# A change to a kernel

A Trainium2 kernel in Tile. Each change is traced through the code before it is run; then its result is given, and at the end why.

## The inputs

From the reference program:

~~~python
D_MODEL = 1024
BATCH = 1
SEQ = 512
DEPTH = 1
DEC_BATCH = 8
DEC_SEQ = 4
PAST_LEN = 256
PAGE_SIZE = 128
D_CONV = 512
CONV_WIDTH = 3
N_HEADS = 8
HEAD_DIM = 64
D_ATTN = N_HEADS * HEAD_DIM
Q_BLOCK = 128
N_GROUPS = 4
EXPERTS_PER_GROUP = 4
N_EXPERTS = N_GROUPS * EXPERTS_PER_GROUP
TOP_K = 2
D_EXPERT = 512
LN_EPS = 1e-5
DEEPNORM_ALPHA = (2 * DEPTH) ** 0.25
DEEPNORM_BETA = (8 * DEPTH) ** -0.25
N_IN = 3 * D_CONV + 3 * D_ATTN + N_HEADS + 2 * D_MODEL
SPLIT_POINTS = (D_CONV, 2 * D_CONV, 3 * D_CONV,
                3 * D_CONV + D_ATTN, 3 * D_CONV + 2 * D_ATTN, 3 * D_CONV + 3 * D_ATTN,
                3 * D_CONV + 3 * D_ATTN + N_HEADS, 3 * D_CONV + 3 * D_ATTN + N_HEADS + D_MODEL)
kernel_name = 'hybrid_conv_fox_hmoe_decode_step'
_drawn_inputs = setup_inputs
def setup_inputs(seed: int = 0) -> dict:
    key = jax.random.key(seed)
    ks = jax.random.split(key, 24)
    n_pages = PAST_LEN // PAGE_SIZE
    n_used = DEC_BATCH * n_pages
    n_pool = n_used + (n_used + 3) // 4
    f32 = jnp.float32
    nrm = lambda k, shape, s: jax.random.normal(k, shape, f32) * s
    page_table = jax.random.permutation(ks[0], n_pool)[:n_used].reshape(DEC_BATCH, n_pages).astype(jnp.int32)
    return {
        'x_prompt': nrm(ks[1], (BATCH, SEQ, D_MODEL), 1.0),
        'x_sample': nrm(ks[2], (DEC_BATCH, DEC_SEQ, D_MODEL), 1.0),
        'cache_k': nrm(ks[3], (DEPTH, n_pool, PAGE_SIZE, N_HEADS, HEAD_DIM), 1.0),
        'cache_v': nrm(ks[4], (DEPTH, n_pool, PAGE_SIZE, N_HEADS, HEAD_DIM), 1.0),
        'cache_logf': jax.nn.log_sigmoid(3.0 + nrm(ks[5], (DEPTH, n_pool, PAGE_SIZE, N_HEADS), 1.0)),
        'state_conv': nrm(ks[6], (DEPTH, DEC_BATCH, CONV_WIDTH - 1, D_CONV), 0.5),
        'page_table': page_table,
        'w_in': nrm(ks[7], (DEPTH, D_MODEL, N_IN), D_MODEL ** -0.5),
        'b_f': 3.0 + nrm(ks[8], (DEPTH, N_HEADS), 0.5),
        'conv_w': nrm(ks[9], (DEPTH, CONV_WIDTH, D_CONV), 0.5),
        'w_conv_out': nrm(ks[10], (DEPTH, D_CONV, D_MODEL), D_CONV ** -0.5),
        'w_attn_out': nrm(ks[11], (DEPTH, D_ATTN, D_MODEL), D_ATTN ** -0.5),
        'w_o': nrm(ks[12], (DEPTH, D_MODEL, D_MODEL), DEEPNORM_BETA * D_MODEL ** -0.5),
        'ln1_g': 1.0 + nrm(ks[13], (DEPTH, D_MODEL), 0.05),
        'ln1_b': nrm(ks[14], (DEPTH, D_MODEL), 0.02),
        'w_group': nrm(ks[15], (DEPTH, D_MODEL, N_GROUPS), D_MODEL ** -0.5),
        'w_router': nrm(ks[16], (DEPTH, D_MODEL, N_EXPERTS), D_MODEL ** -0.5),
        'w1': nrm(ks[17], (DEPTH, N_EXPERTS, D_MODEL, D_EXPERT), D_MODEL ** -0.5),
        'w3': nrm(ks[18], (DEPTH, N_EXPERTS, D_MODEL, D_EXPERT), D_MODEL ** -0.5),
        'w2': nrm(ks[19], (DEPTH, N_EXPERTS, D_EXPERT, D_MODEL), DEEPNORM_BETA * D_EXPERT ** -0.5),
        'ln2_g': 1.0 + nrm(ks[20], (DEPTH, D_MODEL), 0.05),
        'ln2_b': nrm(ks[21], (DEPTH, D_MODEL), 0.02),
    }
def setup_inputs(seed=0):
    import zlib
    import numpy as np
    out = dict(_drawn_inputs(seed))
    spreads = {}
    factors = {'cache_logf': 4.753, 'ln2_b': 2.755}
    for name, (base, spread) in spreads.items():
        noise = np.random.default_rng([zlib.crc32(name.encode()), seed]).standard_normal(out[name].shape)
        drawn = base * np.exp(spread * noise) if base else spread * noise
        out[name] = __import__('jax').numpy.asarray(drawn.astype(out[name].dtype))
    for name, factor in factors.items():
        out[name] = (out[name] * factor).astype(out[name].dtype)
    return out
~~~

## The kernel

This version passes the check below. Parts that the changes do not touch are left out, as marked.

~~~python
from contextlib import ExitStack
import concourse.bass as bass
import concourse.tile as tile
from concourse import mybir
from concourse._compat import with_exitstack
from concourse.masks import make_identity
import concourse._compat as _compat
def _quiet(msg, *args, **kwargs):
    kwargs.pop("level", None)
_compat.warn_once_per_call_stack = _quiet
_compat.log.warn_once_per_call_stack = _quiet
F32 = mybir.dt.float32
F32R = mybir.dt.float32r
BF = mybir.dt.bfloat16
F16 = mybir.dt.float16
I32 = mybir.dt.int32
AF = mybir.ActivationFunctionType
ALU = mybir.AluOpType
AX = mybir.AxisListType.X
PSUM = bass.MemoryType.PSUM
D = 1024
NPR = 512
NSM = 32
T = NPR + NSM
HT = T // 2
NT = 5
NH = 8
HD = 64
PG = 128
NE = 16
NG = 4
EG = 4
NR = NG + NE
DE = 512
EPS = 1e-5
ALPHA = 2.0 ** 0.25
CAP = 96
BIG = 1.0e30
FAR = 1024.0
NRB = 2
NPRE = 6
UN0 = 2
SB = 3
NE0 = 2
TAIL = """add01 mean0- square0- add11 mean1- square1- add20 add21 mean2- square2- inverse0- factor0p norm_pool0-
# ... lines 46 to 48 left out
WB = 4
KC = 2
ORDER = (4, 0, 1, 2, 3)
RING = ["pre"] * NPRE + ["rawb"] * NRB + ["raw"] * 2 + ["half"] * 6
LAG = 2
MID = 4
FIRST = (1, 2, 3, 0, 4)
WARM = 8
HOLDO = 1
WS = 1
XF = 3
QK0 = 5
QK1 = 4
WX = 1
WU = 1
XW = 3
CW = 3
X1Q = "gggaa"
ACQ = "gggaa"
AQ0 = 3
PE0 = 2
P0 = 1000
PM = 2
ZPE = (3, 4)
AHEAD = 5
THR0 = 16
YB = 2
NXG = 3
VW = 260
LATE = (15, 16, 17)
ACTU = (13, 14)
C_XC, C_BG, C_CG, C_Q, C_K, C_V, C_FG, C_GA, C_GB = 0, 512, 1024, 1536, 2048, 2560, 3072, 3080, 4104
@with_exitstack
def layer_kernel(ctx: ExitStack, tc: tile.TileContext, i_, o_):
# ... lines 83 to 88 left out
    cf_rows = i_["cache_logf"].rearrange("l n p h -> (l n) (p h)")
    n_rows = ck_rows.shape[0]
    n_pool = cf_rows.shape[0]
    st_rows = i_["state_conv"].rearrange("l n r c -> (l n r) c")
    ptab = i_["page_table"]
# ... lines 94 to 112 left out
    def rows_of(t):
        return 128 if t < 4 else NSM
    x1d = tc.dram_tile([T, D], F32, name="x1d")
    acc = tc.dram_tile([T, D], F32, name="acc")
    cdr = tc.dram_tile([NH, NPR], F32, name="cdr")
    const = ctx.enter_context(tc.tile_pool(name="const", bufs=1))
    base_p = ctx.enter_context(tc.tile_pool(name="basep", bufs=1))
    psum = ctx.enter_context(tc.tile_pool(name="psum", bufs=1, space=PSUM))
    ph1 = ExitStack()
    p1 = ph1.enter_context(tc.tile_pool(name="p1", bufs=1))
    pha = ExitStack()
    pa = pha.enter_context(tc.tile_pool(name="pa", bufs=1, side="right"))
    def half(name, shape, dt=F32):
        return base_p.tile(shape, dt, name=name, tag="half", bufs=6)
    def halves_of(name, shape, dt=F32):
        return [half(f"{name}{a}", shape, dt) for a in range(2)]
    def ps_mm(name):
        return psum.tile([128, 2, 512], F32, name=name, tag="mm", bufs=2)
    def ps_s(name):
        return psum.tile([128, 512], F32, name=name, tag="s", bufs=2)
    def ps_t(name):
        return psum.tile([128, 4, 128], F32, name=name, tag="t", bufs=1)
    def ps_o(name):
        return psum.tile([128, 4, 128], F32, name=name, tag="o", bufs=1)
    def split(src, shape, name, eng=None):
        h = base_p.tile(shape, F32R, name=name + "h", tag="wh", bufs=WB)
        l = base_p.tile(shape, F32R, name=name + "l", tag="wl", bufs=WB)
        nc.scalar.activation(h, src, AF.Copy)
        (eng or nc.vector).tensor_sub(l, src, h.bitcast(F32))
        return h, l
    def mm3(out, ah, al, bh, bl, first, last):
        mm(out, al, bh, start=first, stop=False)
        mm(out, ah, bl, start=False, stop=False)
        return mm(out, ah, bh, start=False, stop=last)
    onesb = const.tile([128, 128], BF, name="onesb")
    nc.vector.memset(onesb, 1.0)
    wake = ps_s("wake")
    for a in range(WARM):
        mm(wake, onesb, onesb.unsqueeze(1).to_broadcast([128, 4, 128]), start=True, stop=True)
    ident = const.tile([128, 128], F32, name="ident")
    make_identity(nc, ident)
    def f8(name, dt=F32, shape=None):
        return p1.tile(shape or [128, 4, T], dt, name=name, tag="f8", bufs=5)
    def raw_tile(name, w=256):
        return base_p.tile([128, 8, w], F32, name=name, tag="raw", bufs=2)
    def raw_in(c0, name, w=256):
        r = raw_tile(name, w)
        raw_ins.append(nc.sync.dma_start(r, w_in[:, :, c0:c0 + w]))
        return r
    raw_ins = []
    xa = [f8(f"xa{a}", shape=[128, 2, D]) for a in range(3)]
    def x_in(t):
        n = rows_of(t)
        nc.sync.dma_start(xa[t // 2][:n, t % 2], x_p[t * 128:(t + 1) * 128, :] if t < 4 else x_s)
    x_in(0)
    rv = [raw_tile("wv0", VW)]
    for a in range(2):
        nc.sync.dma_start(rv[0][:, 4 * a:4 * a + 4], w_in[:, 4 * a:4 * a + 4, C_V:C_V + VW])
    x_in(1)
    x_in(2)
    x_in(3)
    x_in(4)
    rv.append(raw_in(C_V + VW, "wv1", VW))
    bfb = pa.tile([128, NH], F32, name="bfb")
    nc.gpsimd.dma_start(bfb, i_["b_f"].to_broadcast([128, NH]))
    cw = p1.tile([128, 3, 4], F32, name="cw")
    nc.gpsimd.dma_start(cw, i_["conv_w"].rearrange("l j (f p) -> p (l j) f", p=128),
                        allow_slow_non_contiguous=True)
    st_sb = p1.tile([16, 512], F32, name="st_sb", tag="stsb")
    nc.gpsimd.dma_start(st_sb, st_rows)
    ptb = pa.tile([128, 16], I32, name="ptb")
    nc.gpsimd.dma_start(ptb, ptab.rearrange("n j -> (n j)").unsqueeze(0).to_broadcast([128, 16]))
    pt16 = pa.tile([16, 1], I32, name="pt16")
    for j in range(2):
        nc.gpsimd.dma_start(pt16[8 * j:8 * j + 8, :], ptab[:, j:j + 1])
    wrr = const.tile([128, 8, NR], F32, name="wrr")
    nc.gpsimd.dma_start(wrr[:, :, :NG], w_g)
    nc.gpsimd.dma_start(wrr[:, :, NG:], w_r)
    gb = const.tile([128, 2, 8], F32, name="gb")
# ... lines 192 to 196 left out
    def x_feat(t):
        n = rows_of(t)
        cs = slice(t * 128, t * 128 + n)
        pm = [ps_t("xT"), ps_o("xT")]
        for k in range(8):
            nc.tensor.transpose(pm[k // 4][:, k % 4, :n], xa[t // 2][:n, t % 2, k * 128:(k + 1) * 128], ident[:n, :n])
        done = [nc.scalar.activation(xth[a][:, :, cs], pm[a][:, :, :n], AF.Copy) for a in range(2)]
        done += [nc.vector.tensor_sub(xtl[a][:, :, cs], pm[a][:, :, :n], xth[a][:, :, cs].bitcast(F32))
                 for a in range(2)]
        if t == NT - 1:
            for a in range(2):
                nc.vector.tensor_copy(smp[:, 4 * a:4 * a + 4], pm[a][:, :, :n])
        return done
    smp = pa.tile([128, 8, NSM], F32, name="smp")
    sel = const.tile([128, NSM], F32, name="sel")
    halves = [(0, slice(0, HT)), (1, slice(HT, T))]
    def sample_rows(name, smp, w_of, n, part):
        pm = ps_mm(name)
        for i in range(2):
            for c in range(4):
                k = 2 * c + i
                mm(pm[32 * c:32 * c + 32, 0, :n], smp[:, k], w_of(k), start=i == 0, stop=i == 1,
                   skip_group_check=True)
        nc.scalar.activation(part[:, :n], pm[:, 0, :n], AF.Copy)
        mm(pm[:NSM, 1, :n], sel, part[:, :n], start=True, stop=True)
        return pm[:NSM, 1, :n]
    v = pa.tile([128, NT, 512], F32, name="v")
    zf = pa.tile([128, NT, NH], F32, name="zf")
    nc.gpsimd.memset(zf[:, 4], 0.0)
    xs = [x_feat(0)]
    x0 = xs[0]
    nc.vector.tensor_reduce(sel, ident.rearrange("p (c j) -> p j c", c=4), axis=AX, op=ALU.add)
    for un in range(2):
        hl = []
        for a in (0, 3, 6):
            with ExitStack() as st:
                if un or a:
                    for i in x0[1::2]:
                        st.enter_context(tc.issue_after(i.ins))
                hl.append(split(rv[un][:, a:min(a + 3, 8)], [128, min(3, 8 - a), VW], "wv"))
        def w_of(k):
            return hl[k // 3][0][:, k % 3], hl[k // 3][1][:, k % 3]
        for t in (range(NT) if un == 0 else (4, 0, 1, 2, 3)):
            n = rows_of(t)
            if un == 0 and t + 1 < NT and t:
                xs.append(x_feat(t + 1))
                x0 = xs[min(t + 1, XW)]
            if t < 4:
                pm = ps_mm("pv")
                ts = slice(t * 128, t * 128 + n)
                for k in range(8):
                    if (un, t, k) == (0, 0, XF):
                        xs.append(x_feat(1))
                        x0 = xs[min(1, XW)]
                    mm3(pm[:n, 0, :VW], xth[k // 4][:, k % 4, ts], xtl[k // 4][:, k % 4, ts], *w_of(k), k == 0, k == 7)
                pv = pm[:n, 0, :VW]
            else:
                part = pa.tile([128, VW], F32, name="vpart", tag="at_t", bufs=2)
                pv = sample_rows("pvs", smp, lambda k: rv[un][:, k], VW, part)
            if un == 0:
                nc.scalar.activation(v[:n, t, :VW], pv, AF.Copy)
            else:
                nc.scalar.activation(v[:n, t, VW:], pv[:, :512 - VW], AF.Copy)
                nc.vector.tensor_add(zf[:n, t], pv[:, 512 - VW:], bfb[:n])
    nc.gpsimd.dma_start(vp_o.rearrange("(t p) c -> p t c", p=128), v[:, :4])
    nc.gpsimd.dma_start(vs_o, v[:NSM, 4])
    zz = zf.rearrange("p t h -> p (t h)")
    lft = pa.tile([128, NT, NH], F32, name="lft")
    def fs(name):
        return pa.tile([128, NT * NH], F32, name=name)
    az, ez, u, lu = fs("az"), fs("ez"), fs("uz"), fs("lu")
    nc.scalar.activation(az, zz, AF.Abs)
    nc.scalar.activation(ez, az, AF.Exp, scale=-1.0)
    nc.vector.tensor_scalar(u, ez, 1.0, None, op0=ALU.add)
    ln_done = nc.scalar.activation(lu, u, AF.Ln)
    wtab = const.tile([128, 1], F32, name="wtab")
    if WX:
        with tc.issue_after(ln_done.ins):
            nc.scalar.activation(wtab, az[:, 0:1], AF.Exp, scale=0.0)
    nc.vector.tensor_scalar(lu, lu, 1e-30, None, op0=ALU.add)
    nc.vector.tensor_scalar(u, u, 1.0, 1e-30, op0=ALU.subtract, op1=ALU.add)
    nc.vector.reciprocal(u, u)
    nc.vector.tensor_mul(lu, lu, u)
    nc.vector.tensor_mul(lu, lu, ez)
    nc.vector.scalar_tensor_tensor(lft.rearrange("p t h -> p (t h)"), zz, 0.0, lu, op0=ALU.min, op1=ALU.subtract)
    nc.gpsimd.dma_start(fp_o.rearrange("(t p) h -> p t h", p=128), lft[:, :4])
    nc.gpsimd.dma_start(fs_o, lft[:NSM, 4])
    held = ExitStack()
    held.enter_context(tc.issue_after(xs[CW][-1].ins))
    identb = const.tile([128, 128], BF, name="identb")
    nc.vector.tensor_copy(identb, ident)
    ones = pa.tile([128, 288], F32, name="ones")
    nc.gpsimd.memset(ones, 1.0)
    upto = pa.tile([128, 128], F32, name="upto")
    nc.gpsimd.affine_select(upto, ones[:, :128], pattern=[[1, 128]], compare_op=ALU.is_ge, fill=0.0,
                            base=0, channel_multiplier=-1)
    upto4 = pa.tile([NSM, NSM], F32, name="upto4")
    nc.gpsimd.affine_select(upto4.rearrange("p (n q) -> p n q", q=4),
                            upto[:NSM, :NSM].rearrange("p (n q) -> p n q", q=4), pattern=[[-4, 8], [0, 4]],
                            compare_op=ALU.is_ge, fill=0.0, base=0, channel_multiplier=1)
    cmask = pa.tile([128, 128], BF, name="cmask")
# ... lines 298 to 300 left out
    later = pa.tile([128, 128], F32, name="later")
    nc.gpsimd.affine_select(later, ones[:, :128], pattern=[[-1, 128]], compare_op=ALU.is_gt, fill=0.0,
                            base=0, channel_multiplier=1)
    before = const.tile([128, 128], BF, name="before")
    nc.gpsimd.affine_select(before, ones[:, :128], pattern=[[1, 128]], compare_op=ALU.is_gt, fill=0.0,
                            base=0, channel_multiplier=-1)
    rsel = pa.tile([NH, 4, NH, 4], F32, name="rsel")
# ... lines 308 to 310 left out
    prow = const.tile([128, 1], I32, name="prow")
    nc.gpsimd.iota(prow, pattern=[[0, 1]], base=0, channel_multiplier=1)
    pcol = const.tile([128, 1], F32, name="pcol")
    nc.vector.tensor_copy(pcol, prow)
    slot = const.tile([128, CAP], BF, name="slot")
    nc.gpsimd.iota(slot, pattern=[[1, CAP]], base=1, channel_multiplier=0,
                   allow_small_or_imprecise_dtypes=True)
    rn = pa.tile([128, 2], F32, name="rn")
    rni = pa.tile([128, 2], I32, name="rni")
# ... lines 320 to 322 left out
    coln = p1.tile([128, 2, 8, 4], F32, name="coln", tag="trc", bufs=2)
# ... lines 324 to 327 left out
    smask = pa.tile([128, 2, 32], BF, name="smask")
    for g in range(2):
        a = p1.tile([128, 32], F32, name="sma", tag="tra", bufs=2)
        b = p1.tile([128, 32], F32, name="smb", tag="trb", bufs=2)
        nc.vector.tensor_scalar(a, coln[:, 0].rearrange("p a b -> p (a b)"), -4.0 * g, rn[:, 0:1],
                                op0=ALU.add, op1=ALU.is_equal)
        nc.vector.tensor_scalar(b, coln[:, 1].rearrange("p a b -> p (a b)"), rn[:, 1:2], None,
                                op0=ALU.is_le)
        nc.vector.tensor_mul(a, a, b)
        nc.vector.tensor_scalar(smask[:, g], a, 1.0, BIG, op0=ALU.subtract, op1=ALU.mult)
    pgi = pa.tile([128, 16], I32, name="pgi")
# ... lines 339 to 341 left out
    def page(rows, x, slot_):
        nc.gpsimd.indirect_dma_start(out=pages[slot_ // 4][:, slot_ % 4], out_offset=None, in_=rows,
                                     in_offset=bass.IndirectOffsetOnAxis(ap=pgi[:, x:x + 1], axis=0))
    for x in range(8):
        page(ck_rows, x, x)
    def proj_steps(wh, wl, box, name="pj"):
        pm = ps_mm(name)
        for hf, cs in halves:
            for k in range(8):
                mm3(pm[:, hf, :HT], wh[:, k], wl[:, k], xth[k // 4][:, k % 4, cs], xtl[k // 4][:, k % 4, cs], k == 0, k == 7)
                if k == 3:
                    yield
            if hf == 0:
                yield
        box.append(pm[:, :, :HT])
    def proj(wh, wl):
        box = []
        for _ in proj_steps(wh, wl, box):
            pass
        return box[0]
    def h2(ap):
        return ap.rearrange("p (a b) -> p a b", a=2)
    def cols(raw, c, name):
        return split(raw[:, :, c * 128:(c + 1) * 128], [128, 8, 128], name)
    qT, kT = f8("qT"), f8("kT")
    def qk_steps(un):
        raws = [raw_in(c0 + 256 * un, "wqk") for c0 in (C_Q, C_K)]
        for c in range(2):
            for dst, raw, sc in ((qT, raws[0], HD ** -0.5), (kT, raws[1], 1.0)):
                box = []
                yield from proj_steps(*cols(raw, c, "wqk"), box)
                nc.scalar.activation(h2(dst[:, 2 * un + c]), box[0], AF.Copy, scale=sc)
                yield
    stT = p1.tile([128, 4, 16], F32, name="stT")
    ych, ycl = f8("ych", F32R), f8("ycl", F32R)
    ctl = p1.tile([128, 4, 2 + 16], F32, name="ctl")
    def conv_steps():
        for un in range(2):
            rc = raw_in(C_CG + 256 * un, "wcg")
            rx = raw_in(C_XC + 256 * un, "wxc")
            rb = None
            vs = []
            for c in range(2):
                f = 2 * un + c
                box = []
                yield from proj_steps(*cols(rc, c, "wcg"), box)
                cg = p1.tile([128, T], F32, name="cg", tag="tra", bufs=2)
                nc.scalar.activation(h2(cg), box[0], AF.Copy)
                yield
                box = []
                yield from proj_steps(*cols(rx, c, "wxc"), box)
                pm = box[0]
                U = p1.tile([128, 2 + NPR + 48], F32, name="U", tag="trb", bufs=2)
# ... lines 395 to 401 left out
                V = p1.tile([128, T], F32, name="V", tag="trc", bufs=2)
                Vs = V[:, NPR:].rearrange("p (n q) -> p n q", q=4)
                nc.vector.tensor_scalar(V[:, :NPR], U[:, 0:NPR], cw[:, 0, f:f + 1], None, op0=ALU.mult)
                nc.vector.tensor_scalar(Vs, Us[:, :, 0:4], cw[:, 0, f:f + 1], None, op0=ALU.mult)
                for j in (1, 2):
                    nc.vector.scalar_tensor_tensor(V[:, :NPR], U[:, j:j + NPR], cw[:, j, f:f + 1], V[:, :NPR],
# ... lines 408 to 411 left out
                nc.vector.tensor_copy(ctl[:, f, 2:].rearrange("p (n r) -> p n r", r=2), Us[:, :, 4:6])
                vs.append(V)
                yield
            rb = raw_in(C_BG + 256 * un, "wbg")
            for c in range(2):
                f = 2 * un + c
                box = []
                yield from proj_steps(*cols(rb, c, "wbg"), box)
                V = vs[c]
                nc.vector.tensor_mul(h2(V), h2(V), box[0])
                nc.scalar.activation(ych[:, f], V, AF.Copy)
                nc.vector.tensor_sub(ycl[:, f], V, ych[:, f].bitcast(F32))
                yield
    def run(gen, n=10 ** 9):
        for _ in range(n):
            if next(gen, run) is run:
                return
# ... lines 429 to 437 left out
    cq = pa.tile([128, 4, NH], F32, name="cq")
    nc.vector.tensor_copy(cq.rearrange("p t h -> p (t h)"), cpv[:, :32])
    esb = pa.tile([NH, NSM], F32, name="esb")
# ... lines 441 to 444 left out
    nege = pa.tile([NH, NSM], F32, name="nege")
    nc.vector.tensor_scalar(nege, esb, -1.0, None, op0=ALU.mult)
    run(first_qk, QK1)
    sps = ps_o("sps")
    for f in range(4):
        nc.tensor.transpose(sps[:, f, :16], st_sb[:, f * 128:(f + 1) * 128], ident[:16, :16])
    nc.vector.tensor_copy(stT, sps[:, :, :16])
    cqT = ps_t("cqT")
    for t in range(4):
        nc.tensor.transpose(cqT[:NH, t], cq[:, t], ident)
    cc = p1.tile([NH, NPR], F32, name="cc", tag="stsb")
    nc.vector.tensor_copy(cc, cqT[:NH].rearrange("p a b -> p (a b)"))
    nc.gpsimd.dma_start(cdr, cc)
    run(first_qk)
    def later_steps():
        yield from qk_steps(1)
        yield from conv_steps()
    rest = later_steps()
    OT = f8("OT")
    ckbs = {}
    qks = {}
    def scores(pr, i):
        if i == 0:
            ckbs[pr] = pa.tile([128, 2, NPR], F32, name="ckb", tag="ckb", bufs=2)
            for hh in range(2):
                nc.gpsimd.dma_start(ckbs[pr][:, hh], cdr[2 * pr + hh:2 * pr + hh + 1, :].to_broadcast([128, NPR]))
        if i == 1:
            h_ = base_p.tile([128, 2, NPR], F32R, name="qkh", tag="wh", bufs=WB)
            l_ = base_p.tile([128, 2, NPR], F32R, name="qkl", tag="wl", bufs=WB)
            for a, src in enumerate((qT, kT)):
                nc.scalar.activation(h_[:, a], src[:, pr, :NPR], AF.Copy)
                nc.vector.tensor_sub(l_[:, a], src[:, pr, :NPR], h_[:, a].bitcast(F32))
            qks[pr] = (h_, l_)
        n = 128 * (i + 1)
        nm = pa.tile([128, 3, 2], F32, name="nm", tag="nm", bufs=4)
        out = []
        for hh in range(2):
            rs = slice(64 * hh, 64 * hh + 64)
            S = ps_s("S")
            if i == 0:
                mm(S[:, :n], qT[rs, pr, :n], kT[rs, pr, :n], start=True, stop=False, skip_group_check=True)
            else:
                h_, l_ = qks[pr]
                a, b = (slice(i * 128, n), slice(0, n))
# ... lines 489 to 493 left out
            tt = pa.tile([128, 512], F32, name="at_t", tag="at_t", bufs=2)
            nc.vector.scalar_tensor_tensor(tt[:, :n], S[:, :n], cq[:, i, h:h + 1], ckbs[pr][:, hh, :n],
                                           op0=ALU.add, op1=ALU.subtract)
            nc.vector.tensor_reduce(nm[:, 0, hh:hh + 1], tt[:, :n], axis=AX, op=ALU.max, negate=True)
            pp = pa.tile([128, 512], F32, name="at_p", tag="at_p", bufs=4)
            nc.scalar.activation(pp[:, :n], tt[:, :n], AF.Exp, bias=nm[:, 0, hh:hh + 1],
                                 accum_out=nm[:, 1, hh:hh + 1])
            out.append(pp)
        nc.vector.reciprocal(nm[:, 2], nm[:, 1])
        for hh in range(2):
            nc.vector.tensor_scalar(out[hh][:, :n], out[hh][:, :n], nm[:, 2, hh:hh + 1], None, op0=ALU.mult)
        return out
    def weights_t(i, pp):
        ptp = ps_mm("ptp")
        for hh in range(2):
            for j in range(i + 1):
                nc.tensor.transpose(ptp[:, hh, j * 128:(j + 1) * 128], pp[hh][:, j * 128:(j + 1) * 128], ident)
        pt = pa.tile([128, 2, 512], F32, name="at_pt", tag="at_pt", bufs=2)
        n = 128 * (i + 1)
        nc.scalar.activation(pt[:, :, :n], ptp[:, :, :n], AF.Copy)
        return pt
    def values(pr, i, pt):
        po = (ps_t if i % 2 else ps_o)("po")[:, 0]
        for j in range(i + 1):
            for hh in range(2):
                h = 2 * pr + hh
                mm(po[64 * hh:64 * hh + 64], v[:, j, h * HD:(h + 1) * HD], pt[:, hh, j * 128:(j + 1) * 128],
                   start=j == 0, stop=j == i, skip_group_check=True)
        nc.scalar.activation(OT[:, pr, i * 128:(i + 1) * 128], po, AF.Copy)
    jobs = [(pr, i) for pr in range(4) for i in range(4)]
    pp = scores(*jobs[0])
    for x, (pr, i) in enumerate(jobs):
        if x == 13:
            lg = pa.tile([16, PG, NH], F32, name="lg", tag="ckb", bufs=2)
            nc.gpsimd.indirect_dma_start(out=lg.rearrange("p a b -> p (a b)"), out_offset=None, in_=cf_rows,
                                         in_offset=bass.IndirectOffsetOnAxis(ap=pt16[:, 0:1], axis=0))
        run(rest, 1)
        nxt = scores(*jobs[x + 1]) if x + 1 < len(jobs) else None
        pt = weights_t(i, pp)
        run(rest, 1)
# ... lines 534 to 537 left out
    for h in range(NH):
        nc.tensor.transpose(lpv[:, h], lg[:, :, h], ident[:16, :16])
    lt = pa.tile([128, 16, NH], F32, name="lt", tag="lt")
    nc.vector.tensor_copy(lt.rearrange("p x h -> p h x"), lpv)
# ... lines 542 to 547 left out
    dd = pa.tile([128, 2, 64], F32, name="dd", tag="dd")
    nc.vector.tensor_copy(dd, dps[:, 0].rearrange("p (a b) -> p a b", a=2))
    for g in range(2):
        tg = NPR + 16 * g
        qbd = pa.tile([128, 4, 4, 32], F32, name="qbd", tag="at_t", bufs=2)
# ... lines 553 to 559 left out
        eqr = pa.tile([NH, 4, NH, 4], F32, name="eqr", tag="eqr")
# ... lines 561 to 564 left out
        dde = pa.tile([128, 2, 32, 4], F32, name="dde", tag="dde")
# ... lines 566 to 568 left out
        S = ps_s("Ss")
# ... lines 570 to 574 left out
        for j in range(2):
            mm(S[:, j * 128:(j + 1) * 128], dde[:, j].rearrange("p a b -> p (a b)"), ident, start=j == 0, stop=False,
               skip_group_check=True)
        for x in range(8):
            n, j = x // 2, x % 2
            kps = (ps_t if x % 2 else ps_o)("kps")
            for pr in range(4):
                nc.tensor.transpose(kps[:, pr], pages[x // 4][:, x % 4, pr * 128:(pr + 1) * 128], ident)
            page(cv_rows, 8 * g + x, x)
            kt = pa.tile([128, 4, 128], F32, name="kt", tag="at_pt", bufs=2)
            nc.scalar.activation(kt, kps, AF.Copy)
            run(rest, 1)
            for pr in range(4):
# ... lines 588 to 590 left out
        nm = pa.tile([128, 3], F32, name="nms", tag="nm", bufs=4)
        nc.vector.tensor_reduce(nm[:, 0:1], S[:, :288], axis=AX, op=ALU.max, negate=True)
        pp = pa.tile([128, 288], F32, name="sp", tag="at_t", bufs=2)
        nc.scalar.activation(pp, S[:, :288], AF.Exp, bias=nm[:, 0:1], accum_out=nm[:, 1:2])
        nc.vector.reciprocal(nm[:, 2:3], nm[:, 1:2])
        if WS and g == 1:
            nc.scalar.activation(wtab, nm[:, 1:2], AF.Sigmoid, scale=0.0)
        run(rest, 2)
        ptp = ps_t("sptp")
        for j in range(2):
            nc.tensor.transpose(ptp[:, j], pp[:, j * 128:(j + 1) * 128], ident)
        nc.tensor.transpose(ptp[:NSM, 2], pp[:, 256:288], ident)
        pt = pa.tile([128, 3, 128], F32, name="spt", tag="at_pt", bufs=2)
        nc.vector.tensor_copy(pt[:, :2], ptp[:, :2])
# ... lines 605 to 615 left out
        so = pa.tile([128, 512], F32, name="so", tag="at_p", bufs=4)
        nc.vector.tensor_scalar(so, po, nm[:, 2:3], None, op0=ALU.mult)
        run(rest, 1)
        sot = ps_t("sot")
        for pr in range(4):
            nc.tensor.transpose(sot[:, pr], so[:, pr * 128:(pr + 1) * 128], ident)
        sov = sot.rearrange("p a (n h q) -> p a n h q", n=4, h=NH)
        ov = OT[:, :, tg:tg + 16].rearrange("p a (n q) -> p a n q", q=4)
# ... lines 624 to 629 left out
    for t in range(NT):
# ... lines 631 to 634 left out
        ko = pa.tile([128, 4, 128], F32, name="ko", tag="at_pt", bufs=2)
# ... lines 636 to 643 left out
    cpo = p1.tile([2, 512], F32, name="cpo", tag="tra", bufs=2)
# ... lines 645 to 649 left out
    cso = p1.tile([16, 512], F32, name="cso", tag="tra", bufs=2)
    cso_last = nc.vector.tensor_copy(cso, cps[:16].rearrange("p a b -> p (a b)"))
    nc.gpsimd.dma_start(cs_o, cso)
    def raw_4k(src, name, tag="raw"):
        r = base_p.tile([128, 4, 512], F32, name=name, tag=tag, bufs=2)
        nc.sync.dma_start(r, src)
        return r
    pha.close()
    pr_p = ctx.enter_context(tc.tile_pool(name="prp", bufs=1, side="right"))
    loads = []
    ring = {"n": 0, "p": 0, "e": []}
    ring_order = RING
    def raw_e(src, name):
        if ring["e"]:
            return ring["e"].pop(0)
        return raw_load(src, name)
    def raw_load(src, name):
# ... lines 667 to 670 left out
        elif kind == "pre":
            r = pr_p.tile([128, 4, 512], F32, name=name, tag="pre", bufs=NPRE)
        elif kind == "raw":
            r = base_p.tile([128, 4, 512], F32, name=name, tag="raw", bufs=2)
        else:
            r = p2.tile([128, 4, 512], F32, name=name, tag="rawb", bufs=NRB)
# ... lines 677 to 688 left out
        if ring["n"] > THR0:
            tc.add_manual_dep(ld.ins, loads[-1 - AHEAD].ins.name,
# ... lines 691 to 695 left out
    def branch(w_out, c_gate, sh, sl, first):
        late = []
        def output(f, e, wh, wl, c):
            m = mix[f // 4][:, f % 4]
            py = ps_mm("py")
            for hf, cs in halves:
                for k in range(4):
                    mm3(py[:, hf, :HT], wh[:, k, c * 128:(c + 1) * 128], wl[:, k, c * 128:(c + 1) * 128],
                        sh[:, k, cs], sl[:, k, cs], k == 0, k == 3)
            if first:
                nc.vector.tensor_mul(h2(m), h2(e), py[:, :, :HT])
            else:
                nc.vector.tensor_mul(h2(e), h2(e), py[:, :, :HT])
                nc.vector.tensor_add(m, m, e)
        for un in range(4):
# ... lines 711 to 716 left out
            for c in range(2):
# ... lines 718 to 720 left out
                e = p1.tile([128, T], F32, name="sg", tag=("tra", "trb", "trc")[f % 3], bufs=2)
# ... lines 722 to 748 left out
    p2 = ctx.enter_context(tc.tile_pool(name="p2", bufs=1))
    msm = p2.tile([128, 8, NSM], F32, name="msm", tag="soh", bufs=2)
# ... lines 751 to 754 left out
    for b in range(NXG):
        xgs.append(p2.tile([128, D], F32, name=f"xg{b}"))
# ... lines 757 to 762 left out
    def lnw(i, w):
        for a, nm_ in enumerate((f"ln{i}_g", f"ln{i}_b")):
            nc.sync.dma_start(w[a], i_[nm_].to_broadcast([128, D]))
        return w
    wr3 = p2.tile([128, 2, 8, 32], F32, name="wr3", tag="xgh", bufs=1)
# ... lines 768 to 772 left out
    def small(name, shape, dt=F32):
        return p2.tile([128] + shape, dt, name=name)
    def bc(ap, k):
        return ap.unsqueeze(len(ap.shape)).to_broadcast(list(ap.shape) + [k])
# ... lines 777 to 788 left out
    stt = p2.tile([128, NT, 2, 6], F32, name="stt")
    mvs = p2.tile([128, NT, 5], F32, name="mvs")
    def ln_stats(z, n, t, a):
        nc.vector.bn_stats(stt[:n, t, a], z[:n, a * 512:(a + 1) * 512])
    def ln_scale(n, t):
        m = mvs[:n, t]
        nc.vector.bn_aggr(m[:, 0:2], stt[:n, t])
        i = nc.vector.tensor_scalar(m[:, 2:3], m[:, 1:2], EPS, None, op0=ALU.add)
        nc.scalar.activation(m[:, 2:3], m[:, 2:3], AF.Sqrt)
        nc.vector.reciprocal(m[:, 3:4], m[:, 2:3])
        return m, i
    warm = p2.tile([128, 1], F32, name="warm")
    nc.vector.memset(warm, 1.0)
    def warm_sqrt():
        nc.scalar.activation(warm, warm, AF.Sqrt)
# ... lines 804 to 808 left out
    lpart = p2.tile([128, NT, 128], F32, name="lpart", tag="xgl", bufs=1)
# ... lines 810 to 813 left out
    def parts_of(x, n, cm=None):
# ... lines 815 to 819 left out
        zT = p2.tile([128, 4, 128], F32, name="zT", tag=("hh", "hl")[x % 2], bufs=1)
# ... lines 821 to 833 left out
        dv = p2.tile([128, 5, 4, 4], F32, name="dv", tag="dv", bufs=2)
# ... lines 835 to 848 left out
    def ln1_out(x):
# ... lines 850 to 852 left out
        x1 = p2.tile([128, D], F32, name="x1", tag="y", bufs=YB)
# ... lines 854 to 879 left out
    for n in range(2):
        cs = slice(n * 512, (n + 1) * 512)
        hl = []
# ... lines 883 to 886 left out
        for x in (FIRST if n == 0 else range(NT)):
            t = order[x]
            if (n, x) == (0, 3):
                ones2 = p2.tile([128, 128], F32, name="ones2", tag="soh", bufs=2)
                nc.gpsimd.memset(ones2, 1.0)
                wsum = p2.tile([128, 2, 32], F32, name="wsum", tag="dv", bufs=2)
# ... lines 893 to 906 left out
            else:
                part = p2.tile([128, 512], F32, name="opart", tag="su", bufs=1)
# ... lines 909 to 911 left out
            if n == 1:
                sc, agg_last = ln_scale(m, t)
                cm = p2.tile([128, NR], F32, name="cm", tag="cm", bufs=2)
# ... lines 915 to 921 left out
                def both(x=x, cm=cm):
                    parts_of(x, 1, cm)
                    if x < NT - 1:
                        ln1_out(x)
# ... lines 926 to 937 left out
    def onehots(e):
        oh = p2.tile([128, NT, CAP], BF, name="soh", tag="soh", bufs=2)
        nc.vector.tensor_tensor(oh, slot.unsqueeze(1).to_broadcast([128, NT, CAP]), bc(pos[:, :, e], CAP),
                                op=ALU.is_equal)
        onehot[e] = oh
        return oh
    def to_index(e, me):
        return nc.vector.tensor_scalar(gix[:CAP, e:e + 1], me, FAR, None, op0=ALU.add)
    def place(e):
        pmt = ps_s("pmt")
        oh = onehots(e)
        for x in range(NT):
            mm(pmt[:CAP, :5], oh[:, x], mv[:, x, e], start=x == 0, stop=x == NT - 1)
        me = p2.tile([CAP, 1], F32, name="me", tag="me", bufs=2)
        nc.vector.tensor_reduce(me, pmt[:CAP, 0:2], axis=AX, op=ALU.add)
        to_index(e, me)
        nc.vector.tensor_reduce(gat[:CAP, e:e + 1], pmt[:CAP, 2:5], axis=AX, op=ALU.add)
    def gather(e):
        return nc.gpsimd.indirect_dma_start(out=xgs[e % NXG][:CAP], out_offset=None, in_=x1d,
                                     in_offset=bass.IndirectOffsetOnAxis(ap=gix[:CAP, e:e + 1], axis=0),
                                     bounds_check=T - 1, oob_is_err=False)
    def place_early(e):
        oh = onehots(e)
        pm0 = ps_s("pm0")
        for x in range(NT):
            mm(pm0[:CAP, :1], oh[:, x], tokh[:, x:x + 1], start=x == 0, stop=x == NT - 1)
        return to_index(e, pm0[:CAP, :1]), gather(e)
    def gates_early(e):
        oh = onehot[e]
        pg0 = ps_s("pg0")
        for x in range(NT):
            mm(pg0[:CAP, :3], oh[:, x], mv[:, x, e, 2:5], start=x == 0, stop=x == NT - 1)
        nc.vector.tensor_reduce(gat[:CAP, e:e + 1], pg0[:CAP, :3], axis=AX, op=ALU.add)
# ... lines 971 to 981 left out
    pick = p2.tile([128, NT, NE], F32, name="pick", tag="dv", bufs=2)
    m1, m2, gm = small("m1", [NT]), small("m2", [NT]), small("gm", [NT])
    nc.vector.tensor_mul(pick, oh1, el)
    nc.vector.tensor_reduce(m1, pick, axis=AX, op=ALU.add)
    nc.vector.tensor_mul(pick, oh2, el)
    nc.vector.tensor_reduce(m2, pick, axis=AX, op=ALU.add)
    ge = small("ge", [NT, 4])
    nc.vector.tensor_mul(ge, goh, gl)
    nc.vector.tensor_reduce(gm, ge, axis=AX, op=ALU.add)
# ... lines 991 to 993 left out
    nc.vector.tensor_reduce(pg, ge, axis=AX, op=ALU.add)
# ... lines 995 to 1008 left out
    gr = p2.tile([128, NT, NE], F32, name="gr", tag="dv", bufs=2)
# ... lines 1010 to 1023 left out
    nc.vector.tensor_reduce(pmax, pos.rearrange(flat), axis=AX, op=ALU.max)
# ... lines 1025 to 1030 left out
    def pieces(raw, name):
        out = []
        for b in range(2):
            ring["p"] += 1
            pool = ring["p"] <= PE0 or (ring["p"] > P0 and ring["p"] % PM == 0)
            with ExitStack() as st:
                if not pool and ring["p"] <= 8:
                    st.enter_context(tc.issue_after(gix0.ins))
                out.append(split(raw[:, 2 * b:2 * b + 2], [128, 2, 512], name, nc.gpsimd if pool else None))
        return out
    def x_t(e):
        xh = p2.tile([128, 8, CAP], F32R, name="xgh", tag="xgh", bufs=1)
        xl = p2.tile([128, 8, CAP], F32R, name="xgl", tag="xgl", bufs=1)
        for q in range(2):
            pp = (ps_t if q == 0 else ps_o)("xgT")
            for k in range(4):
                nc.tensor.transpose(pp[:, k, :CAP], xgs[e % NXG].rearrange("c (p k) -> c k p", k=8)[:CAP, 4 * q + k],
                                    ident[:CAP, :CAP])
            sl = slice(4 * q, 4 * q + 4)
            nc.scalar.activation(xh[:, sl], pp[:, :, :CAP], AF.Copy)
            nc.vector.tensor_sub(xl[:, sl], pp[:, :, :CAP], xh[:, sl].bitcast(F32))
        return xh, xl
    def up(e, i, pab, xh, xl):
        for a in range(2):
            raw = raw_e((w1, w3)[i][:, e, 4 * a:4 * a + 4], "we")
            hl = pieces(raw, "we")
            for kk in range(4):
                k = 4 * a + kk
                wh, wl = hl[kk // 2]
                mm3(pab[:CAP, i], xh[:, k], xl[:, k], wh[:, kk % 2], wl[:, kk % 2], k == 0, k == 7)
    def glu(pab):
        su = p2.tile([CAP, 512], F32, name="su", tag="su", bufs=1)
        nc.scalar.activation(su, pab[:CAP, 0], AF.Silu)
        nc.vector.tensor_mul(su, su, pab[:CAP, 1])
        return su
    def h_t(su, tag=None):
# ... lines 1067 to 1069 left out
        if tag:
            both = p2.tile([128, 8, CAP], F32R, name="hhl", tag=tag, bufs=1)
            hh, hl_ = both[:, :4], both[:, 4:]
        else:
            hh = p2.tile([128, 4, CAP], F32R, name="hh", tag="hh", bufs=1)
            hl_ = p2.tile([128, 4, CAP], F32R, name="hl", tag="hl", bufs=1)
# ... lines 1076 to 1080 left out
    def down_pieces(e, n):
        return pieces(raw_e(w2[:, e, :, n * 512:(n + 1) * 512], "wd"), "wd")
    def down_mm(py, hl, hh, hl_, ks=range(4)):
        for k in ks:
            wh, wl = hl[k // 2]
            pe_last.append(mm3(py[:CAP], hh[:, k], hl_[:, k], wh[:, k % 2], wl[:, k % 2], k == 0, k == 3))
    def down_half(e, n, hh, hl_):
        hl = down_pieces(e, n)
        py = ps_s("py")
        down_mm(py, hl, hh, hl_)
        return py[:CAP]
    def down(e, hh, hl_):
        y = p2.tile([CAP, D], F32, name="y", tag="y", bufs=YB)
        for n in range(2):
            py = down_half(e, n, hh, hl_)
            nc.scalar.activation(y[:, n * 512:(n + 1) * 512], py, AF.Copy, scale=gat[:CAP, e:e + 1])
        nc.gpsimd.indirect_dma_start(out=acc, out_offset=bass.IndirectOffsetOnAxis(ap=gix[:CAP, e:e + 1], axis=0),
                                     in_=y, in_offset=None, bounds_check=T - 1, oob_is_err=False,
                                     compute_op=ALU.add)
    E0 = NE - KC
    yhl, ohT = {}, {}
    def onehots_t(e):
        if not ohT:
            ohT["all"] = pr_p.tile([CAP, KC, NT, 128], F32R, name="ohT", tag="pre", bufs=NPRE)
        ohp = psum.tile([CAP, NT, 128], BF, name="ohp", tag="o", bufs=1)
        for x in range(NT):
            nc.tensor.transpose(ohp[:, x], onehot[e][:, x], identb)
        ohT[e] = ohT["all"][:, e - E0]
        nc.vector.tensor_copy(ohT[e], ohp)
    def keep_half(e, n, py):
        cs = slice(n * 512, (n + 1) * 512)
        yh, yl = yhl[e][:, 0, cs], yhl[e][:, 1, cs]
        return (nc.scalar.activation(yh, py, AF.Copy, scale=gat[:CAP, e:e + 1]),
                nc.vector.scalar_tensor_tensor(yl, py, gat[:CAP, e:e + 1], yh.bitcast(F32), op0=ALU.mult,
                                               op1=ALU.subtract))
    def down_kept(e, hh, hl_):
        yhl[e] = p2.tile([CAP, 2, D], F32R, name="yhl", tag="rawb", bufs=NRB)
        for n in range(2):
            keep_half(e, n, down_half(e, n, hh, hl_))
# ... lines 1120 to 1157 left out
    def z_load(x):
        t = order[x]
        if x % 2 == 0:
            zt.append(pr_p.tile([128, 2, D], F32, name="z", tag="pre", bufs=NPRE))
        m = rows_of(t)
        z = zt[-1][:m, x % 2]
        nc.sync.dma_start(z, acc[t * 128:t * 128 + m, :])
    def z_part(x, e, ns=(0, 1)):
        m = rows_of(order[x])
        for n in ns:
            cs = slice(n * 512, (n + 1) * 512)
            mm(pz[x][n][:m], ohT[e][:, x, :m], yhl[e][:, 1, cs], start=e == E0, stop=False)
            pe_last.append(mm(pz[x][n][:m], ohT[e][:, x, :m], yhl[e][:, 0, cs], start=False,
                              stop=e == NE - 1 and x not in ZPE))
    pz = {}
    def z_bank(x):
        if x == 2:
            pz[x] = [(ps_t, ps_o)[n]("pz2").rearrange("p a b -> p (a b)") for n in range(2)]
        elif x == SB:
            pz[x] = [ps_s("pz3") for n in range(2)]
        else:
            p = ps_mm("pz")
            pz[x] = [p[:, n] for n in range(2)]
        for e in range(E0, NE - 1):
            z_part(x, e)
# ... lines 1183 to 1186 left out
    lw = pr_p.tile([128, 2, D], F32, name="lnw", tag="pre", bufs=NPRE)
    ln_g, ln_b = lnw(2, [lw[:, a] for a in range(2)])
    nc.scalar.activation(warm[:CAP], su[:, 0:1], AF.Sqrt, scale=0.0)
    junk = p2.tile([128, D], F32, name="junk", tag="y", bufs=YB)
    ws = [p2.tile([128, 8], F32, name=f"ws{t}") for t in range(NT)]
    eps2 = p2.tile([128, 1], F32, name="eps2")
    nc.gpsimd.memset(eps2, EPS / ALPHA ** 2)
    class Rows:
        def __init__(self, t, z, keep=lambda i: i):
            m = rows_of(t)
            self.t, self.m, self.z, self.keep = t, m, z[:m], keep
            self.s, self.nm, self.q, self.r, self.v, self.f, self.s2, self.nf = (ws[t][:m, a:a + 1] for a in range(8))
        def half(self, n):
            return self.z[:, n * 512:(n + 1) * 512]
        def add(self, n, pz):
            self.keep(nc.vector.scalar_tensor_tensor(self.half(n), self.half(n), 1.0, pz[n][:self.m], op0=ALU.mult,
                                                     op1=ALU.add, accum_out=(self.s, self.s2)[n]))
        def copy(self, n, pz):
            self.keep(nc.scalar.activation(self.half(n), pz[n][:self.m], AF.Copy, accum_out=(self.s, self.s2)[n]))
        def mean(self):
            self.keep(nc.vector.tensor_scalar(self.nm, self.s, self.s2, -1.0 / D, op0=ALU.add, op1=ALU.mult))
        def square(self):
            self.keep(nc.scalar.activation(junk[:self.m], self.z, AF.Square, bias=self.nm, accum_out=self.q))
            self.keep(nc.scalar.activation(self.r, self.q, AF.Sqrt, bias=eps2[:self.m], scale=1.0 / D))
        def inverse(self):
            self.keep(nc.vector.reciprocal(self.r, self.r))
        def factor(self, eng):
            k = self.keep
            k(eng.tensor_scalar(self.v, self.q, 1.0 / D, EPS / ALPHA ** 2, op0=ALU.mult, op1=ALU.add))
            if eng is nc.vector:
                self.inverse()
            if eng is nc.vector:
                k(eng.scalar_tensor_tensor(self.f, self.v, self.r, self.r, op0=ALU.mult, op1=ALU.mult))
            else:
                k(eng.tensor_mul(self.f, self.v, self.r))
                k(eng.tensor_mul(self.f, self.f, self.r))
            k(eng.tensor_scalar(self.f, self.f, -0.5, 1.5, op0=ALU.mult, op1=ALU.add))
            k(eng.tensor_mul(self.f, self.f, self.r))
        def gain(self):
            self.keep(nc.vector.scalar_tensor_tensor(self.z, self.z, self.nm, ln_g[:self.m], op0=ALU.add,
                                                     op1=ALU.mult))
        def offset(self):
            self.keep(nc.vector.scalar_tensor_tensor(self.z, self.z, self.f, ln_b[:self.m], op0=ALU.mult,
                                                     op1=ALU.add))
        def offset_half(self, n):
            self.keep(nc.vector.scalar_tensor_tensor(self.half(n), self.half(n), self.f,
                                                     ln_b[:self.m, n * 512:(n + 1) * 512], op0=ALU.mult, op1=ALU.add))
            dst = y_p[self.t * 128:(self.t + 1) * 128, n * 512:(n + 1) * 512]
            self.keep((nc.sync, nc.scalar)[n].dma_start(dst, self.half(n)))
        def scale(self):
            self.keep(nc.scalar.activation(self.z, self.z, AF.Copy, scale=self.f))
        def offset_pool(self):
            self.keep(nc.gpsimd.tensor_add(self.z, self.z, ln_b[:self.m]))
        def norm_pool(self):
            self.keep(nc.gpsimd.tensor_mul(self.nf, self.nm, self.f))
            self.keep(nc.gpsimd.tensor_scalar(self.z, self.z, self.f, self.nf, op0=ALU.mult, op1=ALU.add))
        def gain_pool(self):
            self.keep(nc.gpsimd.tensor_mul(self.z, self.z, ln_g[:self.m]))
        def out(self, eng=nc.sync):
            self.keep(eng.dma_start(y_p[self.t * 128:(self.t + 1) * 128, :] if self.t < 4 else y_s, self.z))
    rows = [Rows(t, zt[x // 2][:, x % 2], tc.keep_in_program_order) for x, t in enumerate(order)]
    e = NE - 1
    yhl[e] = p2.tile([CAP, 2, D], F32R, name="yhl", tag="rawb", bufs=NRB)
    py = ps_s("py")
    down_mm(py, down_pieces(e, 0), *ht2)
    keep_half(e, 0, py[:CAP])
    py = ps_s("py")
# ... lines 1254 to 1256 left out
        hl = down_pieces(e, 1)
# ... lines 1258 to 1289 left out
    with tc.If(top > CAP):
        for e in range(E0, NE):
            yo = p2.tile([CAP, D], F32, name="yo", tag="xgl", bufs=1)
# ... lines 1293 to 1303 left out
        with tc.For_i(0, NE, 1) as e:
            gov = p2.tile([128, NT], F32, name="gov")
# ... lines 1306 to 1313 left out
            for n in range(2):
                wt = base_p.tile([128, 1, 4, 512], F32, name="wt2", tag="raw", bufs=2)
                nc.sync.dma_start(wt, w2[:, bass.ds(e, 1), :, n * 512:(n + 1) * 512])
                wdn.append(wt)
            for t in range(NT):
                m = rows_of(t)
                xt = p2.tile([128, D], F32, name="xt", tag="xgl", bufs=1)
                nc.sync.dma_start(xt[:m], x1d[t * 128:t * 128 + m, :])
                xT = p2.tile([128, 8, 128], F32, name="xoT", tag="xgh", bufs=1)
# ... lines 1323 to 1332 left out
                su = p2.tile([128, 512], F32, name="suo", tag="su", bufs=1)
# ... lines 1334 to 1338 left out
                hT = p2.tile([128, 4, 128], F32, name="hoT", tag="hh", bufs=1)
# ... lines 1340 to 1357 left out
_INS = ['x_prompt', 'x_sample', 'cache_k', 'cache_v', 'cache_logf', 'state_conv', 'page_table',
        'w_in', 'b_f', 'conv_w', 'w_conv_out', 'w_attn_out', 'w_o', 'ln1_g', 'ln1_b',
        'w_group', 'w_router', 'w1', 'w3', 'w2', 'ln2_g', 'ln2_b']
_OUTS = [((1, 512, 1024), 'float32'), ((8, 4, 1024), 'float32'),
# ... lines 1362 to 1364 left out
def kernel(**inputs):
# ... lines 1366 to 1372 left out
    for name in _INS:
        a = _np.ascontiguousarray(inputs[name])
        arrays[f"in_{name}_dram"] = a
        ins[name] = nc.dram_tensor(f"in_{name}_dram", a.shape, _mybir.dt.from_np(a.dtype), kind="ExternalInput").ap()
    for i, (shape, dtype) in enumerate(_OUTS):
        dt = _mybir.dt.from_np(_np.dtype(dtype))
        outs.append(nc.dram_tensor(f"out_{i}_dram", shape, dt, kind="ExternalOutput").ap())
# ... lines 1380 to 1384 left out
~~~

## The check

Each version is built for the chip and then run in the instruction-level simulator with its race detector on. The run must end, and the outputs must be finite and agree with the reference within bounds. A version can fail by a data race, a semaphore race, a deadlock, NaN or inf, wrong values, a read of memory that it has not written, or a refusal by the build. The simulator fills memory that was never written with NaN and refuses most reads of bytes that still belong to an earlier tile. Tile gives a tile its slot at its first write; tiles of one tag take their slots in the order in which the code first writes them, while other ready work may be reordered; a deadlock over slots is found when the kernel is built.

## Change 1, to the kernel above

~~~diff
--- before.py
+++ after.py
@@ -56,7 +56,8 @@
 WARM = 8
 HOLDO = 1
 WS = 1
-XF = 3
+XF = 0
+RV = (0,)
 QK0 = 5
 QK1 = 4
 WX = 1
@@ -134,10 +135,13 @@
         return psum.tile([128, 4, 128], F32, name=name, tag="t", bufs=1)
     def ps_o(name):
         return psum.tile([128, 4, 128], F32, name=name, tag="o", bufs=1)
-    def split(src, shape, name, eng=None):
+    def split(src, shape, name, eng=None, rnd=None):
         h = base_p.tile(shape, F32R, name=name + "h", tag="wh", bufs=WB)
         l = base_p.tile(shape, F32R, name=name + "l", tag="wl", bufs=WB)
-        nc.scalar.activation(h, src, AF.Copy)
+        if rnd:
+            rnd.tensor_copy(h, src)
+        else:
+            nc.scalar.activation(h, src, AF.Copy)
         (eng or nc.vector).tensor_sub(l, src, h.bitcast(F32))
         return h, l
     def mm3(out, ah, al, bh, bl, first, last):
@@ -225,7 +229,6 @@
     nc.gpsimd.memset(zf[:, 4], 0.0)
     xs = [x_feat(0)]
     x0 = xs[0]
-    nc.vector.tensor_reduce(sel, ident.rearrange("p (c j) -> p j c", c=4), axis=AX, op=ALU.add)
     for un in range(2):
         hl = []
         for a in (0, 3, 6):
@@ -233,7 +236,8 @@
                 if un or a:
                     for i in x0[1::2]:
                         st.enter_context(tc.issue_after(i.ins))
-                hl.append(split(rv[un][:, a:min(a + 3, 8)], [128, min(3, 8 - a), VW], "wv"))
+                hl.append(split(rv[un][:, a:min(a + 3, 8)], [128, min(3, 8 - a), VW], "wv",
+                                rnd=nc.vector if un == 0 and a in RV else None))
         def w_of(k):
             return hl[k // 3][0][:, k % 3], hl[k // 3][1][:, k % 3]
         for t in (range(NT) if un == 0 else (4, 0, 1, 2, 3)):
@@ -285,6 +289,7 @@
     held.enter_context(tc.issue_after(xs[CW][-1].ins))
     identb = const.tile([128, 128], BF, name="identb")
     nc.vector.tensor_copy(identb, ident)
+    nc.vector.tensor_reduce(sel, ident.rearrange("p (c j) -> p j c", c=4), axis=AX, op=ALU.add)
     ones = pa.tile([128, 288], F32, name="ones")
     nc.gpsimd.memset(ones, 1.0)
     upto = pa.tile([128, 128], F32, name="upto")
~~~

### Trace

1. The diff, hunk by hunk.
 - Constants: `XF` goes from 3 to 0, and `RV = (0,)` is new.
 - `split`: a new argument `rnd`. If it is set, `rnd.tensor_copy(h, src)` replaces the ScalarE Copy into `h` (tag "wh", `WB` = 4 slots).
 - Before the `un` loop: the `tensor_reduce` that fills `sel` ([128, 32] F32, pool const) from `ident` is removed.
 - In the `un` loop: `rnd=nc.vector` is passed for un = 0, a = 0 only.
 - After `identb`: the same `tensor_reduce` into `sel` appears, below `held.enter_context(...)`.

2. `XF = 0`. The test `(un, t, k) == (0, 0, XF)` now holds at k = 0, so `x_feat(1)` is traced before the first `mm3` of the first group instead of after its third. Could a later trip then miss or repeat a block? At t = 0 the test `un == 0 and t + 1 < NT and t` is false, so no block is added there. At t = 1, 2, 3 blocks 2, 3, 4 are appended, and at t = 4 nothing is. `xs` ends with 5 entries, as before, and `xs[CW]` = `xs[3]` exists. Block 1 is still traced before t = 1 reads its columns 128:256. It closes.

3. PSUM for `XF = 0`. `x_feat(1)` takes tag "t" and tag "o", one slot each, while `pm` is tag "mm". Could the slots form a cycle? The previous holders of "t" and "o" are the `x_feat(0)` tiles, whose readers are two ScalarE copies and two VectorE subtractions. None of these needs a matmul of `pv`. With k = 0 the accumulation group of `pm` has not yet started, so the transposes sit in front of the group rather than inside it, and they write other banks. No cycle.

4. `split` with `rnd`. For un = 0, a = 0 the source is `rv[0][:, 0:3]`, fp32 [128, 3, 260], and the destination `h` is F32R of the same shape, both in SBUF. The operand shapes agree. VectorE already writes F32R tiles through `tensor_sub(l, ...)`, and the copy is one-source, SBUF to SBUF, so engine and memory are legal. Is the value still a rounded high part? `l` is computed as `src - h` from what `h` really holds, so h + l follows whatever rounding the copy makes.

5. Ordering of that copy. `tensor_sub` reads `h` right after `tensor_copy` on the same engine. The Trainium skill warns that VectorE's drain alone does not make a same-engine read after write safe and that a semaphore is needed. Tile traces both accesses to `h` and emits the needed wait, so the pair is ordered. `RV` holds only 0, so a = 3 and a = 6 stay on ScalarE, as do all of un = 1. `hl` keeps 3 entries per `un`, with at most 4 slots of "wh" and "wl", in unchanged order. Other callers of `split`, such as `cols` and `pieces`, pass no `rnd` and get the old path; `pieces` passes its fourth argument as `eng`, which is still the fourth place.

6. The moved reduce. Who reads `sel`? A reader is in `sample_rows`: `mm(pm[:NSM, 1, :n], sel, part[:, :n], start=True, stop=True)`. There `sel` is the stationary operand, all 128 partitions by 32 columns. In the `un` loop, `sample_rows("pvs", smp, ..., VW, part)` is called whenever t is 4.

7. By hand through the loop. For un = 0, t runs 0, 1, 2, 3, 4: t = 0 to 3 take the `mm3` branch, and t = 4 calls `sample_rows`, the first read of `sel`. For un = 1 the order is 4, 0, 1, 2, 3, so the second read comes on the first trip. Both are traced before the loop ends.

8. Where is the first write now? After the loop come the stores of `v`, the log-sigmoid chain, `held`, `identb`, and only then `nc.vector.tensor_reduce(sel, ...)`. So in the traced order two reads precede the only write. Could another line fill `sel` first? `sel = const.tile([128, NSM], F32, name="sel")` stands after `x_feat`, and from there to the moved reduce every line is printed: `halves`, `sample_rows`, `v`, `zf`, the loop, the `lft` chain. None writes `sel`. The omitted lines 192 to 196 stand before the tile exists.

9. Could Tile move the reduce ahead of those matmuls? Dependencies are recorded from the order in which the code makes accesses. A read traced first followed by a write is a write-after-read pair: the write must wait for the read. So no reordering can put the reduce first; the recorded dependence holds it behind the very matmuls that need its result. The block `held` adds only a further same-engine edge behind `xs[3][-1]`, which does not help the earlier reads.

10. What do the reads meet? `sel` is a const tile with its own name as tag and one slot, and the slot is given at the first write. At the first matmul there has been no write, so `sel` holds nothing of its own. The bytes are either never written, hence NaN in the simulator, or belong to nothing yet. If the values were let through, NaN would enter `pm[:NSM, 1]`, then `v[:32, 4]` and `zf`, and thus the sample rows' outputs. The bad read itself comes before any such output.

11. The reduce at its new place is otherwise legal: `ident` is written long before, its shape is [128, 32, 4] reduced to [128, 32], and `identb` before it on VectorE touches other bytes. Any use of `sel` later than this would be served properly, but the two early uses are not.

12. Weighing. The `XF` and `RV` parts close. The moved `sel` reduce leaves `sample_rows` reading an unwritten tile at un = 0, t = 4 on every schedule. The forecast is a failure as a read of memory not yet written. A build-time refusal or a slot deadlock over the tile with no slot are the lesser possibilities, and NaN in the outputs would only be the later consequence.

Verdict before the run: it reads memory that it has not written, or goes out of bounds (chance of passing: 2 in 100).

### Result

The version read memory that it had not written, or went out of bounds.

~~~text
RuntimeError: Attempt to read data for sbuf tensor sel_126 (id: 25) accessed memory that's uninitialized
~~~

## Trying a fix

Steps 6 to 10 found this fault: `sel_126` in the message is the tile `sel`, which `sample_rows` reads at t = 4 before the moved `tensor_reduce` writes it. A repair has to put that write before the `un` loop; its old place, above `for un in range(2):`, does so outside `held`.

~~~diff
--- before.py
+++ after.py
@@ -230,4 +230,5 @@
     xs = [x_feat(0)]
     x0 = xs[0]
+    nc.vector.tensor_reduce(sel, ident.rearrange("p (c j) -> p j c", c=4), axis=AX, op=ALU.add)
     for un in range(2):
         hl = []
@@ -290,5 +291,4 @@
     identb = const.tile([128, 128], BF, name="identb")
     nc.vector.tensor_copy(identb, ident)
-    nc.vector.tensor_reduce(sel, ident.rearrange("p (c j) -> p j c", c=4), axis=AX, op=ALU.add)
     ones = pa.tile([128, 288], F32, name="ones")
     nc.gpsimd.memset(ones, 1.0)
~~~

With the reduce traced before the loop, both reads of `sel` become reads after a write, and Tile makes them wait for it. No tile or slot is added. What stays new is `XF = 0`, which puts the block 1 transposes ahead of the first group, and the VectorE copy into an F32R tile. A refusal of that copy, or a changed rounding hurting the bounds, is the remaining risk and looks small, since VectorE already writes F32R through `tensor_sub`. Chance of passing: 90 in 100.

The patched version passed the check.

The passing run bears out that the write of `sel` had to precede its first read. The write need not precede the whole loop, as the text before the diff says: a place inside the loop, before that read, also puts the write first. The run also shows that `XF = 0` and the VectorE copy of `RV = (0,)` stand in the simulator; the patched version was not run on a chip. The patch cures the fault. It gives up the later place of the reduce, one part of the change, and keeps the others. Any place after `sel = const.tile(...)` and before the call of `sample_rows` at t = 4 of un = 0 would also put the write first.

## Why change 1 failed

The rule that decides the case is that a read needs an earlier write in code order. The code settles it, since Tile orders accesses as the code makes them, and the message and the passing run bear it out. Before the change the reduce stood ahead of the `un` loop, which protected both reads.

A chip would meet the fault too: the matmul would take whatever bytes lie at that address as its stationary operand, so `v[:, 4]` and `zf[:, 4]` could be wrong for the sample rows (not run).

The trace in hindsight. Steps 7 and 8 decided it, and both hold. Step 8 covers the omitted lines properly, since 192 to 196 stand before the tile exists. The first result settles the doubts of steps 10 and 12: the build gave a program, with no refusal and no slot deadlock, and the simulator stopped at the read before NaN could reach an output. The patched version passed with `XF = 0` and the VectorE copy in place, which agrees with steps 2 to 5.

To carry over. When a change moves the one instruction that fills a constant tile, list every reader in code order, including those inside helper functions called from a loop, and check that the new place comes before the first of those reads.
